# A change to a kernel

A Trainium2 kernel in raw Bass. Each change is traced through the code before it is run; then its result is given, and at the end why.

## The inputs

From the reference program:

~~~python
D_MODEL = 1024
BATCH = 1
SEQ = 512
DEPTH = 2
GRID_W = 64
CTX_LEN = 256
N_MIXERS = 2
N_FNET_LAYERS = (DEPTH + 1) // 2
N_RWKV_LAYERS = DEPTH // 2
N_VRES_LAYERS = N_RWKV_LAYERS - 1
FNET_GROUPS = 4
FNET_GROUP_DIM = D_MODEL // FNET_GROUPS
HEAD_SIZE = 64
N_HEADS = D_MODEL // HEAD_SIZE
D_DECAY_LORA = 64
D_AAA_LORA = 64
D_MV_LORA = 32
D_GATE_LORA = 128
N_DIRS = 2
N_EXPERTS = 16
D_EXPERT = 1024
CAPACITY_FACTOR = 2
NORM_EPS = 1e-6
LNX_EPS = 64e-5
HEAD_DIM = 64
N_GROUP_HEADS = 4
GROUP_WIDTH = N_GROUP_HEADS * HEAD_DIM
MIX_WIDTH = 4 * GROUP_WIDTH
MLA_Q_RANK = 256
MLA_KV_RANK = 128
MLA_NOPE = 64
MLA_ROPE = 32
MLA_V = 64
SWA_KV_HEADS = 2
SWA_WINDOW = 128
IDX_HEADS = 8
IDX_DIM = 32
DSA_TOPK = 256
FOX_HEADS = 4
D_FF = 4 * D_MODEL
ROPE_THETA = 10000.0
Q_BLOCK = 128
EPS = 1e-6
IN_WIDTH = sum(IN_SPLITS)
_drawn_inputs = setup_inputs
def setup_inputs(seed=0):
    out = dict(first_inputs(seed))
    for name, value in second_inputs(seed + 1).items():
        if name != "x":
            out[name + "_2"] = value
    return out
def setup_inputs(seed=0):
    import zlib
    import numpy as np
    out = dict(_drawn_inputs(seed))
    spreads = {}
    factors = {'ada_b': 3.033,
     'fnet_bo': 7.535,
     'rw_w1': 3.38,
     'rw_w2': 3.361,
     'rw_lnx_b': 8.0,
     'mla_q_norm_2': 8.0,
     'mla_kv_norm_2': 5.794,
     'swa_sinks_2': 8.0,
     'fox_b_f_2': 3.88}
    for name, (base, spread) in spreads.items():
        noise = np.random.default_rng([zlib.crc32(name.encode()), seed]).standard_normal(out[name].shape)
        drawn = base * np.exp(spread * noise) if base else spread * noise
        out[name] = __import__('jax').numpy.asarray(drawn.astype(out[name].dtype))
    for name, factor in factors.items():
        out[name] = (out[name] * factor).astype(out[name].dtype)
    return out
~~~

## The kernel

This version passes the check below. Parts that the changes do not touch are left out, as marked.

~~~python
import concourse.bass as bass
from concourse import mybir
from contextlib import ExitStack, contextmanager
import itertools
import math
import numpy as np
D = 1024
KT = D // 128
NX, NC = 512, 256
NE = 16
CAPX, CAPC = 2 * NX // NE, 2 * NC // NE
FILL = CAPX + CAPC
# ... lines 13 to 18 left out
CH, GC = 64, 4
NCH, NCX = (NX + NC) // CH, NX // CH
# ... lines 21 to 52 left out
assert _n <= 4096
PER = {
    "expert_ctx": dict(slab=12, fed=1),
    "expert": dict(slab=6, more=6, fed=1),
    "layer": dict(slab=24, filled=8, fed=0, asked=1, answered=0, nd=32, na=18, np=2),
    "ada": dict(slab=3, filled=3, fed=0, asked=0, answered=0),
}
RK_PE, RK_DVE, RK_ACT, RK_POOL = [], [], [], []
LV_DVE, LV_ACT, LV_POOL = [], [], []
EARLY = (4, 5)
for _d in range(2):
    _a = 1 - _d
    _z = [("z", _a, _j) for _j in range(1, 12)]
    _zs = lambda n: [_z.pop(0) for _ in range(min(n, len(_z)))]
    RK_PE += [("vt", 0), ("vt", 1)] if _d == 0 else []
    RK_PE += [("x0", _d, 0), ("pre", _a, 0), ("pre", _a, 1), ("x0", _d, 1), ("x0", _d, 2)] + _zs(1)
    RK_PE += [("mv", _d, 0)] + _zs(1) + [("mv", _d, 1)] + _zs(1) + [("mv", _d, 2)] + _zs(1)
    RK_PE += [("kn", 0)] * _d + _zs(_d) + [("kn", 1), ("var",)] * _d
    for _l in range(1, 6):
        _n = _l in (1, 5)
        RK_PE += [("T", _d, _l, 0), ("T", _d, _l, 1)] + _zs(_n) + [("T", _d, _l, 2), ("XX", _d, _l, 0)] + _zs(_n)
        RK_PE += [("XX", _d, _l, 1)] + _zs(_l == 5) + [("XX", _d, _l, 2)] + _zs(_n)
    RK_PE += [("gate",), ("bonus",)] * _d
    assert not _z
    RK_PE += [("sb", _a, 0), ("sk", _a, 0), ("wu", _d, 0), ("ba", _a, 0), ("kt", _a, 0), ("sb", _a, 1), ("sk", _a, 1)]
    RK_PE += [("wu", _d, 1), ("wu", _d, 2)] + ([] if _d else [("mean",)]) + [("ba", _a, 1), ("kt", _a, 1)]
    RK_PE += [("ar", _d, 0), ("kv", _d, 0), ("sb", _a, 2), ("sk", _a, 2), ("bc", _d, 0), ("ar", _d, 1), ("kv", _d, 1)]
    RK_PE += [("ba", _a, 2), ("kt", _a, 2), ("bc", _d, 1), ("y", _d, 1), ("kv", _d, 2), ("ar", _d, 2), ("bc", _d, 2), ("y", _d, 2)]
    RK_DVE += [("pp",)] if _d else []
# ... lines 82 to 89 stand in the diff
    RK_DVE += [("mt", _a, 1)] + ([] if _d else [("cen",)]) + [("ar", _d, 0), ("mt", _a, 2), ("bc", _d, 0)]
    RK_DVE += [("ar", _d, 1), ("bc", _d, 1), ("y", _d, 1), ("ar", _d, 2), ("bc", _d, 2), ("y", _d, 2), ("zi", _d)]
    RK_ACT += [] if _d else [("vt", 0), ("vt", 1)]
    RK_ACT += [("pw", _a), ("pa", _a), ("pwc", _a), ("pac", _a)] + [("kq",)] * _d
    RK_ACT += [("mv", _d, _b) for _b in range(3)] + [("kn", 0), ("kn", 1), ("var",)] * _d
# ... lines 95 to 101 stand in the diff
RK_BANK = {"vt": (0, 1), "x0": (2, 3, 2), "mv": (0, 1, 0), "kn": (1, 4), "var": (5,), "T": (2, 3, 2), "gate": (5,), "bonus": (6,), "mean": (6,),
           "sb": (4, 4, 4), "sk": (5, 5, 5), "ba": (0, 0, 0), "kt": (1, 1, 1), "wu": (2, 3, 2), "ar": (6, 6, 5)}
RK_READ = {}
for _name in RK_PE:
    _k, _rest = _name[0], _name[1:]
    if _k == "pre":
        RK_READ[_name] = {(6, 4)[_rest[1]]: [("act", (("pw", "pwc")[_rest[1]], _rest[0]))],
                          (7, 5)[_rest[1]]: [("act", (("pa", "pac")[_rest[1]], _rest[0]))]}
    elif _k == "XX":
        _pair = 4 * (_rest[2] % 2)
        RK_READ[_name] = {_pair: [("lva", _name)], _pair + 1: [("lva", _name)]} if _rest[1] < 5 else {(0, 4, 1)[_rest[2]]: [("lva", _name)]}
    elif _k == "z":
        RK_READ[_name] = {6: [("dve", _name)]} if _rest[1] < 11 else {}
        if _rest[1] == GC:
            RK_READ[_name][7] = [("dve", ("yf", _rest[0]))]
    elif _k == "kv":
        RK_READ[_name] = {(7, 3, 7)[_rest[1]]: [("dve", ("bc",) + _rest)]}
        if _rest[1]:
            RK_READ[_name][(None, 2, 4)[_rest[1]]] = [("dve", ("y",) + _rest)]
    elif _k in ("bc", "y"):
        RK_READ[_name] = {}
    else:
        _by = {"sb": ("act", ("nt",) + _rest), "sk": ("dve", ("mt",) + _rest), "mean": ("dve", ("cen",)), "gate": ("dve", ("res",))}
        _by.update({_q: ("dve", _name) for _q in ("x0", "ar", "bonus")}, T=("lvd", _name))
        RK_READ[_name] = {RK_BANK[_k][_rest[-1] if _rest else 0]: [_by.get(_k, ("act", _name))]}
RK_FREE, _last = {}, {}
for _before in (1, 0):
    for _name in RK_PE:
        RK_FREE[_name] = {_b: [(_e, _s, _was - _before) for _e, _s in _steps] for _b in RK_READ[_name] if _b in _last
# ... lines 131 to 138 left out
ATTENTION = [(_v, _i) for _v in VARIANTS for _i in range(NX // 128)]
# ... lines 140 to 159 left out
for _u in range(len(ATTENTION)):
    _more = _u + 1 < len(ATTENTION)
    AT_PE += [("T", _u, 0), ("T", _u, 1)] + [("L", _u + 1, 0), ("L", _u + 1, 1)] * _more + [("OT", _u - 1)] * (_u > 0)
    AT_PE += [("T", _u, 2), ("T", _u, 3)] + [("L", _u + 1, 2), ("L", _u + 1, 3)] * _more + [("A", _u)]
    AT_ACT += [("pt", _u, 0), ("pt", _u, 1)] + [("exp", _u + 1, 0), ("exp", _u + 1, 1)] * _more + [("ot", _u - 1)] * (_u > 0)
    AT_ACT += [("pt", _u, 2), ("pt", _u, 3)] + [("exp", _u + 1, 2), ("exp", _u + 1, 3)] * _more
    AT_DVE += [("red", _u + 1, _h) for _h in range(HEADS)] * _more + [("ev", _u)] + [("keep", 3)] * (_u == 3)
# ... lines 167 to 187 left out
    def next(self, *name):
        at = place_in(self.order, name)
        n, self.last = at - self.last, at
        assert n > 0, name
        return n
    def one(self, *name):
        n = self.next(*name)
        assert n == 1, name
        return n
# ... lines 197 to 241 left out
class Side:
# ... lines 243 to 250 left out
    def next(self, name):
        self.t[name].n += 1
        return self.t[name].at()
# ... lines 254 to 260 left out
    def next_bank(self):
        self.bank += 1
        return self.K.banks[(self.bank - 1) % self.width]
# ... lines 264 to 292 left out
def build(nc, slabs_d, vecs_d, tabs1_d, tabs2_d, aux_d, lora_d, x_d, ctx_d, out_d, kv_d):
# ... lines 294 to 298 left out
    with stack:
        def sb(name, shape):
# ... lines 301 to 303 left out
        ring = [sb(f"ring{s}", [128, KT, HALF]) for s in range(RING)]
        resx, resc = sb("resx", [128, KT, NX]), sb("resc", [128, KT, NC])
        hx, hc = sb("hx", [128, KT, NX]), sb("hc", [128, KT, NC])
        vecs, tabs1 = sb("vecs_sb", [128, NVEC]), sb("tabs1_sb", [128, NTAB1])
        mod = sb("mod", [128, 2, 6, KT, 2])
        mods = mod[:, :, :, :, :].rearrange("p l j k c -> p (l j k) c")
        cell = sb("cell", [1, 1])[:, :]
        tiny = sb("tiny", [128, 1])[:, :]
        work = sb("work", [128, WORK])
# ... lines 313 to 316 left out
        rk_pe, rk_dve, rk_act, rk_pool = (sem(n) for n in ("rk_pe", "rk_dve", "rk_act", "rk_pool"))
# ... lines 318 to 328 left out
        class K:
            wrong = set()
            banks = P
# ... lines 332 to 414 left out
        Rx, o = cut(work, 0, KT + 2, NX), (KT + 1) * NX
# ... lines 416 to 428 left out
        ktile, o = cut(work, o, 768), o + 768
# ... lines 430 to 436 left out
        ETs, o = cut(work, o, 4 * NCH), o + 4 * NCH
        diffs = [diff, cut(work, o - 4 * NCH - 2 * CH - 3 * NX, 768)]
        pp, o = cut(work, o, 10), o + 10
        lnx, o = cut(work, o, 2), o + 2
# ... lines 441 to 445 left out
        for names in (NT, MT, NT, MT):
            names.append(cut(work, o, NCH, CH))
            o += 768
        T = MT
        bd, o = cut(work, o, 768), o + 768
        kd, o = cut(work, o, 768), o + 768
# ... lines 452 to 454 left out
        Ex, o = cut(work, o, NX), o + NX
        XX, o = cut(work, o, 2, NCH, CH), o + 2 * 768
        NL, o = cut(work, o, NCH, CH), o + 768
        WU, o = cut(work, o, NCH, 2 * CH), o + 2 * 768
        Vt, o = cut(work, o, NCH, CH), o + 768
        kn, o = cut(work, o, 768), o + 768
        ksum, o = cut(work, o, NX), o + NX
        ksr, o = cut(work, o, NX), o + NX
# ... lines 463 to 465 left out
        lw65, Lx65, Rev65 = (z.rearrange("p (c n) -> p c n", c=NCH) for z in (lw, Lx, Rev))
# ... lines 467 to 470 left out
        for z in (hxf, ring_a):
            o = 0
            for names, *shape in ((BK, NCH, 2 * CH), (AM, NCH, 2 * CH), (QB, NCX, CH), (QK, NCX, CH)):
                names.append(cut(z, o, *shape))
                o += math.prod(shape)
        ar = [cut(ring_b, at, NCH, 2 * CH) for at in (0, 1536)]
        E3 = ring_b[:, 3072:3840]
        BA = [z[:, 0:2 * NCH * 2 * CH].rearrange("p (h c n) -> p h c n", h=2, c=NCH)[:, :, :, 0:CH] for z in (hxf, ring_a)]
        Z = [Zs[:, d * CH:(d + 1) * CH] for d in range(2)]
        ETd, ETa = ([ETs[:, (2 * q + d) * NCH:(2 * q + d + 1) * NCH] for d in range(2)] for q in range(2))
        At, Bc, Rt = [], [], []
        for z in (hcf, rcf):
            At.append(z[:, 0:768].rearrange("p (c n) -> p c n", c=NCH))
            Bc.append(z[:, 768:1536].rearrange("p (c n) -> p c n", c=NCH))
            Rt.append(z[:, 1536:2048].rearrange("p (c n) -> p c n", c=NCX))
# ... lines 486 to 497 left out
        S, o = cut(work, o, HEADS, NX), o + HEADS * NX
# ... lines 499 to 569 left out
        CHAIN = [tuple(range(NCH)), (3, 2, 1, 0) + tuple(range(NCH - 1, 3, -1))]
# ... lines 571 to 591 left out
        CHUNKED = "p (c n) -> p c n"
        def rk_done(engine, p, *name):
            order = {"pe": RK_PE, "dve": RK_DVE, "act": RK_ACT, "pool": RK_POOL}[engine]
            return {"pe": rk_pe, "dve": rk_dve, "act": rk_act, "pool": rk_pool}[engine], rk_count(order, p, name)
# ... lines 596 to 603 left out
        def _(sp):
# ... lines 605 to 617 left out
            def experts(l, first, apart):
                ahead = RING if l == 0 else 2 * RING
                others = {1: ("act", "g0"), 3: ("dve", "hid0"), 5: ("act", "g1"), 7: ("dve", "hid1"), 10: ("dve", "ys0"), 11: ("dve", "ys1")}
                def pair(i, last=False):
                    by_pe = 0
                    for q in range(12):
# ... lines 624 to 635 left out
                        elif not last or q < 9:
# ... lines 637 to 659 left out
            def load_keys(p):
                sp.dma_start(ktile, kv_d[0, p]).then_inc(k_loaded, 16)
# ... lines 662 to 669 left out
            with sp.Fori(0, KT) as p:
                sp.wait_ge(*rk_done("dve", p, "ksr"))
# ... lines 672 to 687 left out
        def _(pe):
# ... lines 689 to 1079 left out
            def banks(p, *name, after=()):
                front, back = isinstance(p, int) and p < 0, isinstance(p, int) and p == KT
                freed = [(engine, before) + step for steps in RK_FREE[name].values() for engine, step, before in steps
                         if not (front and (step[0] in ("bonus", "res", "mv") or engine == "act" and step in RK_ACT[:RK_ACT.index(("pw", 0))])) and not (back and step[0] != "z")]
                for engine in ("dve", "act", "pool"):
                    order = {"dve": RK_DVE, "act": RK_ACT, "pool": RK_POOL}[engine]
                    last = max(((-step[1], place_in(order, step[2:])) for step in list(after) + freed if step[0] == engine), default=None)
                    if last:
                        pe.wait_ge(*rk_done(engine, p + last[0], *order[last[1] - 1]))
                for engine, order in (("lvd", LV_DVE), ("lva", LV_ACT), ("lvp", LV_POOL)):
                    last = max(((-step[1], place_in(order, step[2:])) for step in list(after) + freed if step[0] == engine), default=None)
                    if last and p + last[0] >= 0:
                        pe.wait_ge(*lv_done(engine, p + last[0], *order[last[1] - 1]))
                pe.sem_inc(pe_steps)
                return [P[b] for b in RK_READ[name]]
            def chunks(b):
                return range(GC * b, GC * b + GC)
            def first_levels(p, d, *groups):
                for b in groups:
                    out, = banks(p, "x0", d, b, after=[("lvp", 0, "nl", d, b)])
# ... lines 1100 to 1102 left out
            def turned_values(p):
                pe.wait_ge(v_loaded, p * 16 + 16)
                for h, cc in enumerate((range(0, 8), range(8, NCH))):
                    out, = banks(p, "vt", h)
# ... lines 1107 to 1109 left out
            def lora_products(p, d):
                if d == 0:
                    pe.wait_ge(k_loaded, p * 32 + 64)
                for h, (at, n) in enumerate(((NC, NX), (0, NC))):
                    outw, outa = banks(p, "pre", d, h)
                    pe.matmul(outw[:, 0:n], wa2[two[d], 0:128], HW[two[d], at:at + n], start=True, stop=True)
                    pe.matmul(outa[:, 0:n], wa2[two[1 - d], 128:256], HA[two[1 - d], at:at + n], start=True, stop=True).then_inc(rk_pe, rk.next("pre", d, h))
            def key_sums(p, h):
                at, n = ((0, NC), (NC, NX))[h]
                out, = banks(p, "kn", h, after=[("act", 0, "kq")])
                mm(out[:, 0:n], headones, kn[:, at:at + n], 0, 1).then_inc(rk_pe, rk.next("kn", h))
            def head_sums(p, name, x, engine, step):
                out, = banks(p, name, after=[(engine, 0) + step])
                mm(out[:, :], headones, x, 0, 1).then_inc(rk_pe, rk.next(name))
            def gate_product(p):
                pe.wait_ge(g_loaded, p * 16 + 16)
                out, = banks(p, "gate", after=[("act", 0, "var")])
                mm(out[:, :], g2p, HG, 0, 1).then_inc(rk_pe, rk.next("gate"))
            def values_in(p, d, b):
                out, = banks(p, "mv", d, b, after=[("act", 0, "vt", 1), ("dve", 1 - d, "mt", d, b)])
# ... lines 1130 to 1144 left out
            def level_t(p, d, l, b):
                banks(p, "T", d, l, b, after=[("lva", 0, "XX", d, l - 1, b)] if l > 1 else [("lvp", 0, "ni", d, b), ("dve", 0, "x0", d, b)])
                level_products(d, l, b).then_inc(rk_pe, rk.one("T", d, l, b))
            def level_x(p, d, l, b):
                banks(p, "XX", d, l, b, after=[("lvd", 0, "T", d, l, b)])
                double_products(d, l, b).then_inc(rk_pe, rk.one("XX", d, l, b))
            def middle_levels(p, d):
                xx, ts = (lv_count(order, p, (name, d, 2, 0)) for order, name in ((LV_ACT, "XX"), (LV_DVE, "T")))
                with pe.Fori(0, 3) as i:
                    for b in range(3):
                        pe.wait_ge(lv_act, i * 3 + (xx - 3 + b))
                        if b == 2:
                            pe.wait_ge(lv_dve, i * 3 + ts)
                        pe.sem_inc(pe_steps)
                        level_products(d, 2, b).then_inc(rk_pe, 1)
                    for b in range(3):
                        pe.wait_ge(lv_dve, i * 3 + (ts + b))
                        if b == 2:
                            pe.wait_ge(lv_act, i * 3 + xx)
                        pe.sem_inc(pe_steps)
                        double_products(d, 2, b).then_inc(rk_pe, 1)
                for l in range(2, 5):
                    for name in ("T", "XX"):
                        for b in range(3):
                            rk.one(name, d, l, b)
            def chain(p, d, j):
                c = CHAIN[d][j]
                out = banks(p, "z", d, j, after=[("dve", d, "zi", d) if j == 1 else ("dve", 0, "z", d, j - 1)]
                             + [("dve", d, "yf", 1 - d)] * (j == GC))
                if c >= GC:
                    m = heads2(P[7][:, CH * (c - GC):CH * (c - GC + 1)], Z[d], Rt[d][:, c - GC, :])
                if j < NCH - 1:
                    m = heads2(out[0][:, 0:CH], At[d][:, c, :], Z[d])
# ... lines 1178 to 1184 stand in the diff
                    mk = heads2(outk[:, q * 128:q * 128 + n], kd[:, c * CH:(c + 1) * CH], ar[d][:, c, 0:n], across=True)
                mb.then_inc(rk_pe, rk.next("sb", d, b))
                mk.then_inc(rk_pe, rk.one("sk", d, b))
            def turned_keys(p, d, b):
                outb, = banks(p, "ba", d, b)
                outk, = banks(p, "kt", d, b)
                for q, c in enumerate(chunks(b)):
                    turn2(outb[:, q * CH:(q + 1) * CH], bd[:, c * CH:(c + 1) * CH])
                    mb = turn2(outb[:, 256 + q * CH:256 + (q + 1) * CH], ar[d][:, c, 0:CH])
                    mk = turn2(outk[:, q * CH:(q + 1) * CH], kd[:, c * CH:(c + 1) * CH], across=True)
                mb.then_inc(rk_pe, rk.next("ba", d, b))
                mk.then_inc(rk_pe, rk.one("kt", d, b))
            def inverse_times(p, d, b):
                out, = banks(p, "wu", d, b, after=[("lva", 0, "XX", d, 5, b), ("act", 0, "mv", d, b)])
                for q, c in enumerate(chunks(b)):
                    m = heads2(out[:, q * 128:(q + 1) * 128], XT[:, c, :], AM[d][:, c, :])
                m.then_inc(rk_pe, rk.one("wu", d, b))
            def other_term(outs, d, b, q, part):
                c = GC * b + q
                if part == 0:
                    return heads2(outs[0][:, q * CH:(q + 1) * CH], BK[d][:, c, CH:128], Vt[:, c, :], first=q == 0, last=False, across=True)
                return heads2(outs[1][:, q * CH:(q + 1) * CH], Vt[:, c, :], QK[d][:, c - GC, :], first=q == 0, last=False, across=True)
            def chunk_products(p, d, b, beside=None):
                out, = banks(p, "ar", d, b, after=[("act", 0, "wu", d, b)] + [("pool", 1 - d, "qm", d, b)] * (b > 0))
                if beside is not None:
                    others = banks(p, "kv", d, beside)
                for q, c in enumerate(chunks(b)):
                    m = heads2(out[:, q * 128:q * 128 + CH], WU[:, c, 0:CH], BK[d][:, c, 0:CH])
                    if beside is not None:
# ... lines 1214 to 1218 left out
                m.then_inc(rk_pe, rk.one("ar", d, b))
                if beside is not None:
                    mo.then_inc(rk_pe, rk.one("kv", d, beside))
            def chunk_sums(p, d, b, beside=None):
                outs = [P[n] for n in RK_READ["kv", d, b]]
                pe.wait_ge(*rk_done("pe", p, "kv", d, b))
                if beside is not None:
                    others = banks(p, "kv", d, beside)
# ... lines 1227 to 1248 left out
            for p in range(KT):
                for d in range(2):
# ... lines 1251 to 1290 left out
                    else:
                        gate_product(p)
                        head_sums(p, "bonus", ksr, "dve", ("ksr",))
# ... lines 1294 to 1313 left out
            for j in range(1, NCH):
# ... lines 1315 to 1321 left out
            dense_summed([(Rx[:, 1:KT + 1, :], NX)], [(sqx3, P[7], NX)], 2)
# ... lines 1323 to 1330 left out
            def at_ready(l, *name, after=()):
                for engine, order in (("dve", AT_DVE), ("act", AT_ACT)):
                    last = max((place_in(order, step[1:]) for step in list(after) + AT_FREE.get(name, []) if step[0] == engine), default=0)
# ... lines 1334 to 1340 left out
            with me.loop("layer", 2) as l:
# ... lines 1342 to 1351 left out
                def rotated(name):
                    out = at_ready(l, "rot", name, after=[("dve", "u", name)])
                    mm(out[:, :], tab2(f"rot{TURN[name][2]}"), sines[TURNED.index(name) % 3], 0, 1).then_inc(at_pe, ak.one("rot", name))
                def index_scores(i, half):
                    n = 128 * (i + 1)
                    for h in range(4 * half, 4 * half + 4):
                        out = at_ready(l, "ix", i, h, after=[("dve", "r", "cki")])
                        rows = slice(32 * (h % 4), 32 * (h % 4) + 32)
                        mm(out[:, 0:n], Fm[rows, 10 + h // 4, 128 * i:128 * i + 128], Fm[rows, 17, 0:n], 0, 1).then_inc(at_pe, ak.one("ix", i, h))
                def low_rank(j):
                    out = at_ready(l, "uq", j, after=[("dve", "nrm")])
# ... lines 1363 to 1368 left out
                def forgets(h):
                    out = at_ready(l, "fg", h, after=[("dve", "lf", 2)])
# ... lines 1371 to 1373 left out
                def logits(u, pair):
# ... lines 1375 to 1378 left out
                    for h in pair:
                        outs.append(at_ready(l, "L", u, h, after=[("dve", "keep", i)] * (v == "dsa" and i > 0)))
# ... lines 1381 to 1393 left out
                def turned(u, h):
                    v, i = ATTENTION[u]
                    k0, k1 = span(v, i)
                    out = at_ready(l, "T", u, h, after=[("act", "exp", u, h)])
# ... lines 1398 to 1400 left out
                def times_values(u, h):
# ... lines 1402 to 1404 left out
                    out = at_ready(l, "A", u, after=[("act", "pt", u, h)])
# ... lines 1406 to 1409 left out
                def turned_rows(u):
                    out = at_ready(l, "OT", u, after=[("dve", "ev", u)])
# ... lines 1412 to 1441 left out
                for j, tiles in enumerate(((0, 1), (2,))):
                    out = at_ready(l, "ss", j, after=[("act", "x", "ackv")])
# ... lines 1444 to 1469 left out
                for tt in range(4):
# ... lines 1471 to 1475 left out
                    elif tt == 1:
                        forgets(0)
                        forgets(1)
                    elif tt == 2:
# ... lines 1480 to 1498 left out
                at_ready(l, after=[("act", "x", "dk1"), ("dve", "r", "ck1")])
# ... lines 1500 to 1580 left out
        def _(act):
# ... lines 1582 to 1695 left out
            for what, half in WIDE:
                for b, m4, at, n in wide(what, half):
                    f = 4 * half + m4
                    dst = Rx[:, 1 + f, :] if what == "r" else {"k": Kst, "v": Vst}[what][:, f, at:at + n]
# ... lines 1700 to 1705 left out
            ONE = lambda z, n=GC: z.rearrange(CHUNKED, c=n)
            def copied(p, dst, src, *name):
                act.wait_ge(*rk_done("pe", p, *({"nt": "sb"}.get(name[0], name[0]),) + name[1:]))
                act.activation(dst, src, ACT.Copy).then_inc(rk_act, rk.next(*name))
            def turned_values(p):
                copied(p, Vt[:, 0:8, :], ONE(rk_bank("vt", 0)[:, :], 8), "vt", 0)
                copied(p, Vt[:, 8:NCH, :], ONE(rk_bank("vt", 1)[:, 0:256]), "vt", 1)
            def squared_keys(p):
                act.wait_ge(k_loaded, p * 32 + 64)
                act.activation(kn, ktile, ACT.Square, scale=pp[:, 4:5]).then_inc(rk_act, rk.next("kq"))
            def sigmoids(p, d):
                act.wait_ge(*(rk_done("dve", p, "pp") if d == 0 else rk_done("pool", p - 1, "kds", 0)))
                for h, (names, lo, hi) in enumerate(((("pw", "pa"), GC, NCH), (("pwc", "pac"), 0, GC))):
# ... lines 1719 to 1721 left out
                    act.activation(lw65[:, lo:hi, 1:65], bw[:, 0:n].rearrange(CHUNKED, c=hi - lo), ACT.Sigmoid, bias=pp[:, d:d + 1]).then_inc(rk_act, rk.next(names[0], d))
                    act.activation(bd[:, lo * CH:hi * CH], ba[:, 0:n], ACT.Sigmoid, bias=pp[:, 2 + d:3 + d]).then_inc(rk_act, rk.next(names[1], d))
            def key_factors(p, d):
                act.wait_ge(*rk_done("act", p, "pac", d))
                act.activation(kd, bd, ACT.Identity, bias=pp[:, 9:10], scale=pp[:, 5:6]).then_inc(rk_act, rk.next("ka", d))
# ... lines 1727 to 1729 left out
            def key_logs(p):
                logs(p, kn[:, 0:NC], rk_bank("kn", 0)[:, 0:NC], eps[:, 0:1], 1.0, "kn", 0)
                logs(p, kn[:, NC:768], rk_bank("kn", 1)[:, :], eps[:, 0:1], 1.0, "kn", 1)
            def key_roots(p):
                act.wait_ge(*rk_done("act", p, "kn", 1))
                act.activation(kn, kn, ACT.Exp, scale=-0.5).then_inc(rk_act, rk.next("kr"))
# ... lines 1736 to 1743 left out
            def affine(p):
                act.wait_ge(*rk_done("dve", p, "yn"))
                act.activation(Yc, Yc, ACT.Identity, bias=lnx[:, 1:2], scale=lnx[:, 0:1]).then_inc(rk_act, rk.next("aff"))
            def decays(p, d):
                act.wait_ge(*rk_done("dve", p, "scan", d))
                incl, excl = (Lx65[:, :, 1:65], Lx65[:, :, 0:64]) if d == 0 else (Rev65[:, :, 0:64], Rev65[:, :, 1:65])
                act.activation(lw65[:, :, 1:65], excl, ACT.Exp, scale=DECAY)
                act.activation(Ex.rearrange(CHUNKED, c=NCX), incl[:, GC:NCH, :], ACT.Exp, scale=DECAY)
                act.activation(ETa[d].unsqueeze(2), Lx65[:, :, 64:65], ACT.Exp, scale=DECAY)
                act.activation(E3.rearrange(CHUNKED, c=NCH), incl, ACT.Exp, scale=-DECAY).then_inc(rk_act, rk.next("exps", d))
            def score_copy(p, d, b):
                if b:
                    act.wait_ge(*rk_done("pe", p, "sb", d, b))
                    act.activation(QB[d][:, GC * b - GC:GC * b, :], ONE(rk_bank("sb", d, b)[:, :])[:, :, CH:128], ACT.Copy)
                copied(p, NT[d][:, GC * b:GC * b + GC, :], ONE(rk_bank("sb", d, b)[:, :])[:, :, 0:CH], "nt", d, b)
# ... lines 1759 to 1956 left out
        def _(v):
# ... lines 1958 to 2219 left out
            for turn, (what, half) in enumerate(WIDE):
                for k in range(KT):
# ... lines 2222 to 2225 left out
                    elif turn:
# ... lines 2227 to 2234 left out
            def r_of(slot):
                return Rx[:, bass.ds(slot, 1), :].rearrange("p a b -> p (a b)")
            def parameters(p):
# ... lines 2238 to 2240 left out
                v.drain()
                v.tensor_scalar(column(9), column(5), -1.0, 1.0, ALU.mult, ALU.add).then_inc(rk_dve, rk.next("pp"))
            def totals(p, d):
                v.wait_ge(*rk_done("act", p - 1 if d == 0 else p, "exps", d))
                v.tensor_copy(ETd[d], ETa[d]).then_inc(rk_dve, rk.one("et", d))
            def first_levels(p, d):
                for b in range(3):
                    v.wait_ge(*rk_done("pe", p, "x0", d, b))
                    v.tensor_tensor(X[:, GC * b:GC * b + GC, :], rk_bank("x0", d, b)[:, 0:256].rearrange(CHUNKED, c=GC),
                                    bc(eye2.unsqueeze(1), 128, GC, CH), ALU.add).then_inc(rk_dve, rk.one("x0", d, b))
            def level(p, d, l, b):
                v.wait_ge(*rk_done("pe", p, "T", d, l, b))
                v.tensor_tensor(T[d][:, GC * b:GC * b + GC, :], rk_bank("T", d, l, b)[:, 0:256].rearrange(CHUNKED, c=GC),
                                bc(levels[:, 1 - d, l, :].unsqueeze(1), 128, GC, CH), ALU.mult).then_inc(lv_dve, 1)
            def chain(p, d, j):
                v.wait_ge(*rk_done("pe", p, "z", d, j))
                if j < NCH - 1:
                    c = CHAIN[d][j]
                    v.scalar_tensor_tensor(Z[d], rk_bank("z", d, j)[:, 0:CH], ETd[d][:, c:c + 1], Bc[d][:, c, :], ALU.mult, ALU.add).then_inc(rk_dve, rk.next("z", d, j))
                else:
                    v.tensor_tensor(Y, Y, P[7][:, :], ALU.add).then_inc(rk_dve, rk.next("yf", d))
            def scan(p, d):
                v.wait_ge(*rk_done("act", p, "pac", d))
                m = v.tensor_tensor_scan(Lx, tab("chunk"), lw, 0.0, ALU.mult, ALU.add)
                if d == 1:
                    v.drain()
                    m = v.tensor_tensor(Rev65, bc(Lx65[:, :, 64:65], 128, NCH, 65), Lx65, ALU.subtract)
                m.then_inc(rk_dve, rk.next("scan", d))
# ... lines 2269 to 2291 stand in the diff
                incl_d = bc(tab("incl")[:, d * CH:(d + 1) * CH].unsqueeze(1), 128, GC, CH)
                v.wait_ge(*rk_done("pe", p, "sk", d, b))
                p3 = rk_bank("sk", d, b)[:, :].rearrange(CHUNKED, c=GC)
                if b:
                    v.tensor_tensor(QK[d][:, xb, :], p3[:, :, CH:128], incl_d, ALU.mult)
                v.tensor_tensor(MT[d][:, cs_, :], p3[:, :, 0:CH], bc(tab("strict")[:, d * CH:(d + 1) * CH].unsqueeze(1), 128, GC, CH), ALU.mult).then_inc(rk_dve, rk.next("mt", d, b))
            def centred(p):
                v.wait_ge(*rk_done("pe", p, "mean"))
                v.scalar_tensor_tensor(Yc, rk_bank("mean")[:, :], -1.0 / CH, Y, ALU.mult, ALU.add).then_inc(rk_dve, rk.next("cen"))
            def normed(p):
                v.wait_ge(*rk_done("act", p, "rs"))
                v.tensor_tensor(Yc, Yc, sqs, ALU.mult).then_inc(rk_dve, rk.next("yn"))
            def with_bonus(p):
                v.wait_ge(*rk_done("act", p, "aff"))
                v.tensor_tensor(Yc, Yc, bonus, ALU.add).then_inc(rk_dve, rk.next("res1"))
            def gated(p):
                v.wait_ge(*rk_done("pe", p, "gate"))
                v.wait_ge(*rk_done("dve", p, "res1"))
                v.tensor_tensor(r_of(p), Yc, rk_bank("gate")[:, :], ALU.mult).then_inc(rk_dve, rk.next("res"))
            def bonuses(p):
                v.wait_ge(*rk_done("pe", p, "bonus"))
                v.tensor_tensor(bonus, rk_bank("bonus")[:, :], vtile[:, NC:768], ALU.mult).then_inc(rk_dve, rk.one("bonus"))
            def transitions(p, d, b):
                cs_, xb = slice(GC * b, GC * b + GC), slice(GC * b - GC, GC * b)
                v.wait_ge(*rk_done("pe", p, "ar", d, b))
                p3 = rk_bank("ar", d, b)[:, :].rearrange(CHUNKED, c=GC)
                if b:
                    v.tensor_tensor(Rt[d][:, xb, :], p3[:, :, CH:128], ar[d][:, cs_, CH:128], ALU.add)
                v.tensor_tensor(At[d][:, cs_, :], p3[:, :, 0:CH], bc(eye2.unsqueeze(1), 128, GC, CH), ALU.add).then_inc(rk_dve, rk.one("ar", d, b))
            def additions(p, d, b):
                cs_ = slice(GC * b, GC * b + GC)
                v.wait_ge(*rk_done("pe", p, "bc", d, b))
                p3 = rk_bank("kv", d, b)[:, 0:256].rearrange(CHUNKED, c=GC)
                v.tensor_tensor(Bc[d][:, cs_, :], p3, bc(ETd[d][:, cs_].unsqueeze(2), 128, GC, CH), ALU.mult).then_inc(rk_dve, rk.one("bc", d, b))
                if b:
                    v.wait_ge(*rk_done("pe", p, "y", d, b))
                    p2 = P[list(RK_READ["kv", d, b])[1]][:, 0:256]
                    y = Y[:, 256 * (b - 1):256 * b]
                    if d == 0:
                        v.tensor_copy(y, p2).then_inc(rk_dve, rk.one("y", d, b))
                    else:
                        v.tensor_tensor(y, y, p2, ALU.add).then_inc(rk_dve, rk.one("y", d, b))
            def first_state(p, d):
                v.wait_ge(*rk_done("dve", p, "bc", d, 2))
                v.tensor_copy(Z[d], Bc[d][:, CHAIN[d][0], :]).then_inc(rk_dve, rk.one("zi", d))
            v.wait_ge(k_loaded, 32)
            for z in (Y, Rx[:, 0, :], lnx, lnxn, pp, bonus, lw, Yc, sqs, Zs, ETs):
                v.memset(z, 0.0)
            v.memset(eps[:, 0:1], 1e-12)
            v.memset(eps[:, 1:2], 64e-5)
            v.drain()
# ... lines 2343 to 2352 stand in the diff
            for p in range(KT):
                for d in range(2):
                    a = 1 - d
                    if d == 1:
                        parameters(p)
                    totals(p, d)
                    first_levels(p, d)
                    for j in range(1, EARLY[d] + 1):
                        chain(p, a, j)
                    steps = iter(range(EARLY[d] + 1, NCH))
                    for l in range(1, 6):
                        level(p, d, l, 0)
                        level(p, d, l, 1)
                        if l in (1, 5):
                            chain(p, a, next(steps))
                        level(p, d, l, 2)
                        if l in (1, 5):
# ... lines 2370 to 2377 stand in the diff
                            chain(p, a, next(steps))
                        if l == 5 and d == 0:
# ... lines 2380 to 2391 stand in the diff
                                v.tensor_copy(lnx, lnxn).then_inc(rk_dve, rk.one("lnx"))
                            else:
                                weighted_keys(p)
                    if d == 1:
                        gated(p)
                        bonuses(p)
                    masked_scores(p, a, 0)
                    masked_scores(p, a, 1)
                    if d == 0:
                        centred(p)
                    transitions(p, d, 0)
                    masked_scores(p, a, 2)
                    additions(p, d, 0)
                    for b in (1, 2):
                        transitions(p, d, b)
                        additions(p, d, b)
                    first_state(p, d)
                assert rk.rest() == 0
            for j in range(1, NCH):
                chain(KT, 1, j)
            centred(KT)
            normed(KT)
            with_bonus(KT)
            gated(KT)
            v.wait_ge(*rk_done("pool", KT - 1, "qm", 0, 2))
            v.drain().then_inc(slab_used, 2)
            me.first_bank()
            me.width = 7
# ... lines 2420 to 2628 left out
        def _(pool):
# ... lines 2630 to 2652 left out
                    if k > 1:
                        pool.drain()
                    pool.wait_ge(norm_act, me.t["na"].at(k + 1))
                    for sq in parts:
                        m = pool.tensor_tensor(sq[:, 0, :], sq[:, 0, :], sq[:, k, :], ALU.add)
                return m
            me.t["na"].n = 1 + 2 * KT
            squares_summed(range(1, KT - 1), [sqx, sqc]).then_inc(squares_added, 1)
            pool.wait_ge(rows_stored, 96)
            with pool.Fori(0, NE // 2) as i:
                pool.wait_ge(index_ready, i + 1)
                pool.sem_inc(pool_steps)
                pool.indirect_dma_start(rowsx, None, rows_d, bass.IndirectOffsetOnAxis(index[:, 0:1], 0)).then_inc(gathered, 16)
                pool.indirect_dma_start(rowsc, None, rows_d, bass.IndirectOffsetOnAxis(index[0:2 * CAPC, 1:2], 0)).then_inc(gathered, 16)
            def late_biases(first, n, j):
                rows, m = mods[:, first:first + n, :], mod[:, 1, 3 * j + 1, :, :]
                gain = norm_g[:, 1, j, :].unsqueeze(2).to_broadcast([128, KT, 2])
                pool.tensor_tensor(rows, rows, vec("ada_b")[:, first:first + n].unsqueeze(2).to_broadcast([128, n, 2]), ALU.add)
                pool.drain()
                pool.tensor_tensor(m, m, gain, ALU.mult)
                pool.drain()
                pool.tensor_tensor(m, m, gain, ALU.add).then_inc(late_ready, 1)
            pool.wait_ge(late_placed, 2)
            late_biases(48, 24, 0)
            pool.wait_ge(late_placed, 4)
            late_biases(72, 24, 1)
            rk = Steps(RK_POOL)
            def masked_scores(p, d, b):
                xb = slice(GC * b - GC, GC * b)
# ... lines 2682 to 2695 stand in the diff
            for p in range(KT):
                for d in range(2):
                    before = p - 1 if d == 0 else p
                    for b in range(3):
                        cs_ = slice(GC * b, GC * b + GC)
                        pool.wait_ge(*rk_done("act", before, "wu", 1 - d, b))
                        pool.wait_ge(*rk_done("act", before, "nt", d, b))
                        pool.tensor_tensor(NL[:, cs_, :], NT[d][:, cs_, :], levels[:, d, 0, :].unsqueeze(1).to_broadcast([128, GC, CH]), ALU.mult)
                        pool.drain()
                        pool.tensor_tensor(XT[:, cs_, :], NL[:, cs_, :], eye2.unsqueeze(1).to_broadcast([128, GC, CH]), ALU.add).then_inc(lv_pool, 1)
                    for b in range(3):
                        cs_ = slice(GC * b, GC * b + GC)
                        pool.tensor_tensor(NT[d][:, cs_, :], NT[d][:, cs_, :], tab("strict")[:, d * CH:(d + 1) * CH].unsqueeze(1).to_broadcast([128, GC, CH]), ALU.mult)
                    pool.drain()
# ... lines 2710 to 2717 stand in the diff
            me.t["na"].n = 3 * (1 + 2 * KT)
            squares_summed(range(1, KT - 1), [sqx3]).then_inc(squares_added, 1)
            me.t["slab"].n = SLABS - 2 * LAYER_SLABS - NE * EXPERT_SLABS // 2
            me.t["na"].n += 2 * (1 + 2 * KT)
            with me.loop("layer", 2) as l:
                me.t["slab"].n += 8
                me.t["na"].n += 1
                squares_summed(range(1, KT - 1), [sq2]).then_inc(squares_added, 1)
                me.t["na"].n += KT + 1
                def sums(a, s1, s2, s3, s4):
                    pool.tensor_tensor(s3, a["a11"], a["a21"], ALU.subtract).then_inc(ff_pool, 1)
                    pool.tensor_tensor(s1, a["a21"], a["a22"], ALU.add).then_inc(ff_pool, 1)
                    pool.drain()
                    pool.tensor_tensor(s2, s1, a["a11"], ALU.subtract).then_inc(ff_pool, 1)
                    pool.drain()
                    pool.tensor_tensor(s4, a["a12"], s2, ALU.subtract).then_inc(ff_pool, 1)
                for c in range(2):
                    for sl in range(4):
                        pool.wait_ge(slab_loaded[me.slot()], me.landed())
                        w = me.next_slab()
                        for q in range(2):
                            n = 12 * c + 2 * sl + q
                            if n < 2:
                                pool.wait_ge(ff_turned, l * 4 + 1)
                            else:
                                pool.wait_ge(ff_pe, l * FF + (n - 1 if sl else 12 * c))
                            sums(up_weights(w, q), *(z[q] for z in sum_up))
                    for j in range(4):
                        n = 12 * c + 8 + j
# ... lines 2747 to 2926 left out
~~~

## The check

Each version is built for the chip and then run in the instruction-level simulator with its race detector on. The run must end, and the outputs must be finite and agree with the reference within bounds. A version can fail by a data race, a semaphore race, a deadlock, NaN or inf, wrong values, a read of memory that it has not written, or a refusal by the build. The simulator fills memory that was never written with NaN and refuses most reads of bytes that still belong to an earlier tile. The race detector takes semaphore waits and drains, with what follows from them, as order. Queue order serves between TensorE's matmuls and transposes, except in the row-tile case below; on another engine it does not order a compute instruction's write after an earlier compute instruction's read, whatever the distance. It also counts as data races, when nothing orders them, two engines on one PSUM bank and 32-partition quadrant, reads included; two matmuls from different row tiles of one tiling mode into one bank and quadrant; and two Pool instructions in which different Q7 cores both read or both write the same 16 partitions, the cores being counted from each operand's start partition. A wait on an engine's compute instruction covers its earlier compute instructions. Most reads of SBUF or PSUM bytes last written under another tensor's name are refused, padding included.

## Change 1, to the kernel above

~~~diff
--- before.py
+++ after.py
@@ -82,8 +82,7 @@
     _z = [("z", _a, _j) for _j in range(1, 11)] + [("yf", _a)]
     RK_DVE += [("et", _d)] + [("x0", _d, _b) for _b in range(3)] + _zs(EARLY[_d])
     for _l in range(1, 6):
-        _more = {1: [[("scan", _a)], [("kkn",)] * _d], 2: [[("kdk", _a), ("bdk", _a)], [("ksm", _a)] + [("yn",)] * _d],
-                 3: [[("ara", _a)], [("arr", _a)]], 4: [[], [("res1",), ("lnx",)] if _d else [("ksr",)]], 5: [[], []]}[_l]
+        _more = {1: [[("scan", _a)], [("kkn",)] * _d], 2: [[("yn",)] * _d, []], 3: [[("ara", _a)], []], 4: [[], [("res1",), ("lnx",)] if _d else [("ksr",)]], 5: [[], []]}[_l]
         RK_DVE += _zs(_l in (1, 5)) + _zs(_l in (1, 5)) + _more[0] + _zs(_l in (1, 5)) + _more[1] + _zs(_l == 5)
     assert not _z
     RK_DVE += [("res",), ("bonus",)] * _d + [("mt", _a, 0)]
@@ -95,7 +94,7 @@
     RK_ACT += [("ka", _a)] + [("kr",), ("rs",)] * _d + [("exps", _a)] + [("aff",)] * _d
     RK_ACT += [("nt", _a, 0), ("wu", _d, 0), ("ba", _a, 0), ("kt", _a, 0), ("nt", _a, 1), ("wu", _d, 1), ("wu", _d, 2)]
     RK_ACT += [("ba", _a, 1), ("kt", _a, 1)] + ([] if _d else [("sq",)]) + [("nt", _a, 2), ("ba", _a, 2), ("kt", _a, 2)]
-    RK_POOL += [("bds", _a), ("kds", _a), ("qm", _a, 1), ("qm", _a, 2)]
+    RK_POOL += [("kdk", _a), ("bdk", _a), ("ksm", _a), ("bds", _a), ("kds", _a), ("arr", _a), ("qm", _a, 1), ("qm", _a, 2)]
     LV_DVE += [("T", _d, _l, _b) for _l in range(1, 6) for _b in range(3)]
     LV_ACT += [("XX", _d, _l, _b) for _l in range(1, 6) for _b in range(3)]
     LV_POOL += [("nl", _d, _b) for _b in range(3)] + [("ni", _d, _b) for _b in range(3)]
@@ -1178,7 +1177,7 @@
                 m.then_inc(rk_pe, rk.next("z", d, j))
             def scores(p, d, b):
                 n = 2 * CH if b else CH
-                outb, = banks(p, "sb", d, b, after=[("pool", 0, "kds", d), ("dve", 0, "arr", d)])
+                outb, = banks(p, "sb", d, b, after=[("pool", 0, "arr", d), ("dve", 0, "ara", d)])
                 outk, = banks(p, "sk", d, b)
                 for q, c in enumerate(chunks(b)):
                     mb = heads2(outb[:, q * 128:q * 128 + n], bd[:, c * CH:(c + 1) * CH], ar[d][:, c, 0:n])
@@ -2269,23 +2268,12 @@
             def normed_keys(p):
                 v.wait_ge(*rk_done("act", p, "kr"))
                 v.scalar_tensor_tensor(kn, ktile, column(4), kn, ALU.mult, ALU.mult).then_inc(rk_dve, rk.next("kkn"))
-            def raw_keys(p, d):
-                v.wait_ge(*rk_done("act", p, "ka", d))
-                v.tensor_tensor(kd, kd, ktile, ALU.mult).then_inc(rk_dve, rk.next("kdk", d))
-                v.wait_ge(*rk_done("dve", p if d == 0 else p - 1, "kkn"))
-                v.tensor_tensor(bd, bd, kn, ALU.mult).then_inc(rk_dve, rk.one("bdk", d))
-            def keys_summed(p, d):
-                v.wait_ge(*rk_done("dve", p, "kdk", d))
-                if d == 0:
-                    v.tensor_copy(ksum, kd[:, NC:768]).then_inc(rk_dve, rk.next("ksm", d))
-                else:
-                    v.tensor_tensor(ksum, ksum, kd[:, NC:768], ALU.add).then_inc(rk_dve, rk.next("ksm", d))
             def decayed_sums(p, d):
                 v.wait_ge(*rk_done("act", p, "exps", d))
+                v.wait_ge(*rk_done("dve", p if d == 0 else p - 1, "kkn"))
                 v.scalar_tensor_tensor(ar[d][:, :, 0:CH], kn.rearrange(CHUNKED, c=NCH), -1.0, lw65[:, :, 1:65], ALU.mult, ALU.mult).then_inc(rk_dve, rk.next("ara", d))
-            def decayed_queries(p, d):
-                v.tensor_tensor(ar[d][:, GC:NCH, CH:128], r_of(p + 2 if d == 0 else p + 1).rearrange(CHUNKED, c=NCX), Ex.rearrange(CHUNKED, c=NCX), ALU.mult).then_inc(rk_dve, rk.next("arr", d))
             def weighted_keys(p):
+                v.wait_ge(*rk_done("pool", p, "ksm", 1))
                 v.scalar_tensor_tensor(ksr, ksum, column(6), r_of(p + 1), ALU.mult, ALU.mult).then_inc(rk_dve, rk.one("ksr"))
             def masked_scores(p, d, b):
                 cs_, xb = slice(GC * b, GC * b + GC), slice(GC * b - GC, GC * b)
@@ -2343,10 +2331,7 @@
             parameters(-1)
             scan(-1, 0)
             normed_keys(-1)
-            raw_keys(-1, 0)
-            keys_summed(-1, 0)
             decayed_sums(-1, 0)
-            decayed_queries(-1, 0)
             for b in range(3):
                 masked_scores(-1, 0, b)
             v.drain().then_inc(rk_dve, rk.rest())
@@ -2370,8 +2355,8 @@
                             chain(p, a, next(steps))
                         if l == 1:
                             scan(p, a)
-                        elif l == 2:
-                            raw_keys(p, a)
+                        elif l == 2 and d == 1:
+                            normed(p)
                         elif l == 3:
                             decayed_sums(p, a)
                         if l in (1, 5):
@@ -2380,12 +2365,6 @@
                             chain(p, a, next(steps))
                         if l == 1 and d == 1:
                             normed_keys(p)
-                        elif l == 2:
-                            keys_summed(p, a)
-                            if d == 1:
-                                normed(p)
-                        elif l == 3:
-                            decayed_queries(p, a)
                         elif l == 4:
                             if d == 1:
                                 with_bonus(p)
@@ -2682,14 +2661,29 @@
                 pool.wait_ge(*rk_done("act", p, "nt", d, b))
                 pool.tensor_tensor(QB[d][:, xb, :], QB[d][:, xb, :], tab("incl")[:, d * CH:(d + 1) * CH].unsqueeze(1).to_broadcast([128, GC, CH]),
                                    ALU.mult).then_inc(rk_pool, rk.next("qm", d, b))
-            def decayed_bs(p, d):
-                pool.wait_ge(*rk_done("dve", p, "ksm", d))
+            def raw_keys(p, d):
+                pool.wait_ge(*rk_done("act", p, "ka", d))
+                pool.tensor_tensor(kd, kd, ktile, ALU.mult).then_inc(rk_pool, rk.next("kdk", d))
+                pool.wait_ge(*rk_done("dve", p if d == 0 else p - 1, "kkn"))
+                pool.tensor_tensor(bd, bd, kn, ALU.mult).then_inc(rk_pool, rk.one("bdk", d))
+            def keys_summed(p, d):
+                pool.wait_ge(*rk_done("pool", p, "kdk", d))
+                if d == 0:
+                    pool.tensor_copy(ksum, kd[:, NC:768]).then_inc(rk_pool, rk.one("ksm", d))
+                else:
+                    pool.tensor_tensor(ksum, ksum, kd[:, NC:768], ALU.add).then_inc(rk_pool, rk.one("ksm", d))
+            def decayed_keys(p, d):
                 pool.wait_ge(*rk_done("act", p, "exps", d))
-                pool.tensor_tensor(bd, bd, E3, ALU.mult).then_inc(rk_pool, rk.next("bds", d))
-            def decayed_keys(p, d):
-                pool.tensor_tensor(kd, kd, E3, ALU.mult).then_inc(rk_pool, rk.next("kds", d))
-            decayed_bs(-1, 0)
+                pool.wait_ge(*rk_done("pool", p, "ksm", d))
+                pool.tensor_tensor(bd, bd, E3, ALU.mult).then_inc(rk_pool, rk.one("bds", d))
+                pool.tensor_tensor(kd, kd, E3, ALU.mult).then_inc(rk_pool, rk.one("kds", d))
+            def decayed_queries(p, d):
+                r = Rx[:, p + 2 if d == 0 else p + 1, :]
+                pool.tensor_tensor(ar[d][:, GC:NCH, CH:128], r.rearrange(CHUNKED, c=NCX), Ex.rearrange(CHUNKED, c=NCX), ALU.mult).then_inc(rk_pool, rk.one("arr", d))
+            raw_keys(-1, 0)
+            keys_summed(-1, 0)
             decayed_keys(-1, 0)
+            decayed_queries(-1, 0)
             masked_scores(-1, 0, 1)
             masked_scores(-1, 0, 2)
             assert rk.rest() == 0
@@ -2710,8 +2704,10 @@
                     for b in range(3):
                         cs_ = slice(GC * b, GC * b + GC)
                         pool.tensor_tensor(NT[d][:, cs_, :], NT[d][:, cs_, :], eye2.unsqueeze(1).to_broadcast([128, GC, CH]), ALU.add).then_inc(lv_pool, 1)
-                    decayed_bs(p, 1 - d)
+                    raw_keys(p, 1 - d)
+                    keys_summed(p, 1 - d)
                     decayed_keys(p, 1 - d)
+                    decayed_queries(p, 1 - d)
                     masked_scores(p, 1 - d, 1)
                     masked_scores(p, 1 - d, 2)
                 assert rk.rest() == 0
~~~

### Trace

1. Hunks in order.
 - RK_DVE loses kdk, bdk, ksm, arr; yn now sits alone in l=2.
 - RK_POOL gains kdk, bdk, ksm, arr around bds, kds: 8 names per direction, 16 per p.
 - PE `scores` waits for pool arr and dve ara, in place of pool kds and dve arr.
 - DVE: `raw_keys`, `keys_summed`, `decayed_queries` are gone. `decayed_sums` gains a kkn wait and `weighted_keys` a pool ksm wait.
 - DVE prologue and loop calls shrink.
 - Pool gets the moved functions (kd, bd, ksum, ktile, kn, E3, Ex, ar, Rx) in its prologue and loop.

2. Do Pool's counts match? Per direction the calls give kdk, bdk, ksm, bds, kds, arr, qm1, qm2, as in the list. `one` is used for bdk, ksm, bds, kds and arr, each directly after its predecessor. In the prologue kdk 0 stands ninth, so `next` gives 9; the next seven steps reach 16 and `rk.rest() == 0` holds. In the loop the printed steps add 16 per p.

3. Do DVE's counts match? For d=0 the list runs scan 1, ara 1, ksr, with no z between ara and ksr (l=3 and l=4 have none), so `rk.one("ksr")` sees n=1. For d=1 it is scan 0, a z, kkn, yn, ara 0, res1, lnx; the code calls scan, chain, normed_keys, normed (l=2), decayed_sums (l=3), with_bonus, lnx. The prologue order pp, scan, kkn, ara, mt is ascending. These asserts hold.

4. Read after write inside Pool. ksm reads kd behind `rk_done("pool", p, "kdk", d)`. bds reads bd written by bdk; the ksm wait covers bdk, which is earlier. kds writes kd after ksm read it, behind the same wait. ksm 1 reads the ksum that ksm 0 wrote; `decayed_keys(p-1, 0)` waited on that ksm. The Trainium skill warns about a Pool read of another core's partitions; every operand here starts at partition 0, so each core keeps its own 16, and the waits exist besides.

5. Are kd and bd ready? ACT writes bd at pa and pac, then kd at ka while reading bd. Pool waits for ka before kdk, and ka covers pac. bdk then cannot overtake ACT's read of bd. Closed.

6. ktile: does Pool see the DMA, and can the reload overtake Pool? For d=0, kq waits `k_loaded, p*32+64` and stands before ka in RK_ACT, so the ka wait carries the load; at p=-1 the value is 32. SP reloads after `rk_done("dve", p, "ksr")`. ksr now waits for pool ksm 1 at p, which covers kdk 1 and bdk 1, and kdk 0 of the trip before. Without that new wait this would race; with it, it is ordered.

7. kn: Pool's bdk reads it. Pool waits for kkn at p for d=0 and p-1 for d=1; prologue index -1 is incremented by DVE. The next writer is ACT kq, which waits for the load issued after ksr, hence after bdk 1. DVE's ara 1 precedes ksr. DVE's in-place kkn comes after kr, which follows kq. No overwrite is loose.

8. ksum: ksm 0 overwrites what DVE's ksr(p) read. Pool waits for kkn(p) between kdk and ksm; kkn(p) is in the d=1 half, after ksr(p) in the d=0 half. Ordered. ksm 1 only needs Pool's own previous write.

9. ar columns CH:128: `transitions` on DVE reads them, and Pool arr rewrites them. For d=0, arr(p,0) comes after the kkn(p) wait, later than transitions(p,0). For d=1, arr(p,1) comes after exps(p,1); ACT waited for scan(p,1), which DVE issues after transitions(p-1,1). PE's old reads precede those transitions. ara writes columns 0:CH only, which are disjoint.

10. Ex, E3 and lw: next sigmoids and exps on ACT overwrite them. ACT reaches them behind PE `pre` of the next half, which follows `scores`; `scores` waits for pool arr (covering bds, kds) and dve ara. Old readers are all covered. This also covers PE reading kd, bd and both halves of ar.

11. Rx: arr reads slot p+2 or p+1. At p=-1 it is slot 1; the exps wait carries ACT's earlier writes and the kkn wait DVE's. The last trip reads slot 9 of 10, in bounds; who filled it is in left-out lines, and the removed DVE line read the same slot at the same trip. DVE's `gated(p)` writes slot p, whose Pool readers are arr(p-2,0) and arr(p-1,1). DVE has since waited for pool ksm(p,1), which is later than both.

12. Removed DVE waits: the ka wait also kept `parameters(p)` from overwriting pp before ka(p,1) read columns 5 and 9. DVE still waits for exps(p,1) in `decayed_sums`, and ACT issues exps after ka. That closes it. Lx and Rev65 are protected by the same exps wait before the next scan.

13. Cycle? Pool at (p,0) finishes NL, XT and NT first, so PE's T levels are not held by the new work. ksr waits for ksm 1, which needs ka(p,1) and kkn(p-1); neither needs ksr(p). exps needs scan at l=1, before ksr at l=4. sb needs arr, nt needs sb, and qm comes after arr on Pool. At (p,1), bdk 0 waits for kkn(p), which needs kr and the reload after ksr(p); ksr(p) needed only ksm 1, issued in the previous half. No cycle.

14. Operands: tensor_tensor and tensor_copy in SBUF only, no PSUM, so Pool may run them. `Rx[:, p + 2, :]` takes integers, since the Pool loop is a Python range. Shapes are 8 by 64 on each side in arr. Left-out lines might still name a removed DVE step; none printed does.

15. End: DVE waits for pool qm 0 2 at KT-1, which covers all moved work before the memory is reused.

16. No fault follows from the printed lines. The riskiest access is Pool's reading of ktile and kn against the reload and kq; `v.wait_ge(*rk_done("pool", p, "ksm", 1))` before ksr closes it. The forecast is a pass, with the remaining doubt in the left-out lines.

Verdict before the run: it passes the check (chance of passing: 84 in 100).

### Result

The version passed the check. It also gave the right result on a Trainium2 chip.

## Why change 1 passed

A near version failed with a data race:

~~~text
RaceCondition: Single-core race (core 0)
READ(work) without proper synchronization with prior op WRITE(work) which is DVE instruction #857, but this READ is only synchronized with DVE instructions through #856.
Prior Instruction I-22901 : DVE TensorScalarPtr out=[dt.float32@work_set+18724:[[25344, 128], [1, 768]]] in=[dt.float32@work_set+21248:[[25344, 128], [1, 768]], dt.float32@work_set+24884:[[25344, 128], [1, 1]], dt.float32@work_set+18724:[[25344, 128], [1, 768]]] op0=AluOpType.mult reverse0=False op1=AluOpType.mult reverse1=False apply_transpose=False is_tensor_scalar_addr=False is_scalar_tensor_tensor=True is_tensor_tensor_scan=False negate_second_output=False  update:S[rk_dve]+=2
[cut]
~~~

From that version to this one:

~~~diff
--- before.py
+++ after.py
@@ -2271,4 +2271,5 @@
             def decayed_sums(p, d):
                 v.wait_ge(*rk_done("act", p, "exps", d))
+                v.wait_ge(*rk_done("dve", p if d == 0 else p - 1, "kkn"))
                 v.scalar_tensor_tensor(ar[d][:, :, 0:CH], kn.rearrange(CHUNKED, c=NCH), -1.0, lw65[:, :, 1:65], ALU.mult, ALU.mult).then_inc(rk_dve, rk.next("ara", d))
             def weighted_keys(p):
~~~

The easiest place to break is the read of `kn` in DVE's `decayed_sums`. `normed_keys` writes `kn` on the same engine. The old kernel ran `raw_keys` between them, and its wait on "kkn" ordered the later `ara` too. The change moves `raw_keys` and that wait to Pool. In the prologue DVE's remaining wait on "exps" reaches back only to `scan`, which precedes "kkn". The added `v.wait_ge(*rk_done("dve", p if d == 0 else p - 1, "kkn"))` restores the order.

The near version lacks only this line. The message's writer, #857, multiplies a 768-element tensor in place by another and by a column scalar, as `normed_keys` does. Its `+=2` fits the prologue: one skipped "z" stands between "scan" and "kkn" in `RK_DVE`. The printed part of the message does not name the reader. It is likely the prologue's `ara`, since Pool's `bdk` keeps its own kkn wait, and being synchronized through #856 fits a wait that covers `scan`.

The rule comes from the message and from the Trainium skill's vector engine page: the DRAIN between ops does not make a same-engine read after write safe. That page measured stale tails and scalars on trn2. How much of this full-length read would be stale on a chip is not run.

The trace in hindsight. The forecast was right. The trace has a gap at the deciding place, however. Step 1 notes that "`decayed_sums` gains a kkn wait", but no later step follows the write of `kn` by `normed_keys` into DVE's own `ara`. Step 12, headed "Removed DVE waits", treats only the ka wait and leaves out the kkn wait that went with `raw_keys`. Step 16 ranks Pool's reads of `ktile` and `kn` as riskiest; the near run shows DVE's own read of `kn` breaking without its line. Steps 3 and 6 to 9 hold on recount. Steps 10, 11 and 14 rest partly on left-out lines; the pass settles those doubts for the checker.

To carry over. When work moves from the Vector engine to Pool, list every wait inside the removed block and check whether a remaining Vector instruction used it to read an earlier Vector result. Of the Vector engine's own results, a wait on another engine's later step covers only what that step and the earlier ones on its engine waited for, with what follows from those waits.
